# A change to a kernel

A Trainium2 kernel in Tile. Each change is traced through the code before it is run; then its result is given, and at the end why.

## The inputs

From the reference program:

~~~python
D_MODEL = 1024
BATCH = 1
SEQ = 2048
DEPTH = 1
CHUNK = 64
N_PREV_CHUNKS = 8
BAND = N_PREV_CHUNKS + 1
D_MIX = D_MODEL
HEAD_DIM = 64
ATTN_WIDTH = D_MIX // 2
N_ATTN_HEADS = ATTN_WIDTH // HEAD_DIM
CONV_WIDTH = D_MIX // 4
CONV_K = 3
POOL_WIDTH = D_MIX - ATTN_WIDTH - CONV_WIDTH
POOL_WINDOWS = (2, 4, 8, 16)
N_POOL_GROUPS = len(POOL_WINDOWS)
POOL_GROUP = POOL_WIDTH // N_POOL_GROUPS
REL_CLIP = 128
D_IN = 3 * ATTN_WIDTH + 3 * CONV_WIDTH + POOL_WIDTH
D_FF = 4 * D_MODEL
EPS = 1e-6
NEG_INF = -1e30
kernel_name = "hybrid_chunked_attn_conv_pool_trunk"
_drawn_inputs = setup_inputs
def setup_inputs(seed: int = 0) -> dict:
    key = jax.random.key(seed)
    ks = jax.random.split(key, 13)
    f32 = jnp.float32
    L = DEPTH
    x = jax.random.normal(ks[0], (BATCH, SEQ, D_MODEL), f32)
    norm1_g = 1.0 + 0.05 * jax.random.normal(ks[1], (L, D_MODEL), f32)
    w_in = jax.random.normal(ks[2], (L, D_MODEL, D_IN), f32) * D_MODEL ** -0.5
    q_norm_g = 1.0 + 0.05 * jax.random.normal(ks[3], (L, HEAD_DIM), f32)
    k_norm_g = 1.0 + 0.05 * jax.random.normal(ks[4], (L, HEAD_DIM), f32)
    rel_bias = 0.1 * jax.random.normal(ks[5], (L, N_ATTN_HEADS, 2 * REL_CLIP + 1), f32)
    conv_w = jax.random.normal(ks[6], (L, CONV_K, CONV_WIDTH), f32) * CONV_K ** -0.5
    pool_w = jax.random.normal(ks[7], (L, N_POOL_GROUPS, POOL_GROUP, POOL_GROUP), f32) * POOL_GROUP ** -0.5
    pool_scale = 0.5 + 0.1 * jax.random.normal(ks[8], (L, POOL_WIDTH), f32)
    w_out = jax.random.normal(ks[9], (L, D_MIX, D_MODEL), f32) * D_MIX ** -0.5
    norm2_g = 1.0 + 0.05 * jax.random.normal(ks[10], (L, D_MODEL), f32)
    w_mlp1 = jax.random.normal(ks[11], (L, D_MODEL, D_FF), f32) * D_MODEL ** -0.5
    w_mlp2 = jax.random.normal(ks[12], (L, D_FF, D_MODEL), f32) * D_FF ** -0.5
    return {"x": x, "norm1_g": norm1_g, "w_in": w_in, "q_norm_g": q_norm_g,
            "k_norm_g": k_norm_g, "rel_bias": rel_bias, "conv_w": conv_w,
            "pool_w": pool_w, "pool_scale": pool_scale, "w_out": w_out,
            "norm2_g": norm2_g, "w_mlp1": w_mlp1, "w_mlp2": w_mlp2}
def setup_inputs(seed=0):
    import zlib
    import numpy as np
    out = dict(_drawn_inputs(seed))
    spreads = {}
    factors = {'q_norm_g': 8.0, 'k_norm_g': 8.0, 'rel_bias': 8.0}
    for name, (base, spread) in spreads.items():
        noise = np.random.default_rng([zlib.crc32(name.encode()), seed]).standard_normal(out[name].shape)
        drawn = base * np.exp(spread * noise) if base else spread * noise
        out[name] = __import__('jax').numpy.asarray(drawn.astype(out[name].dtype))
    for name, factor in factors.items():
        out[name] = (out[name] * factor).astype(out[name].dtype)
    return out
~~~

## The kernel

This version passes the check below. Parts that the changes do not touch are left out, as marked.

~~~python
from contextlib import ExitStack
import concourse.bass as bass
import concourse.tile as tile
from concourse import mybir
from concourse.masks import make_identity
from concourse._compat import with_exitstack
F32 = mybir.dt.float32
F32R = mybir.dt.float32r
F16 = mybir.dt.float16
BF16 = mybir.dt.bfloat16
AF = mybir.ActivationFunctionType
ALU = mybir.AluOpType
AX = mybir.AxisListType
PSUM = bass.MemoryType.PSUM
DRAM = bass.MemoryType.DRAM
P = 128
D = 1024
S = 2048
H = 8
HD = 64
FF = 4096
EPS = 1e-6
NEG = -1e30
TB = 512
NB = S // TB
NT = TB // P
KT = D // P
TM = 1024
PSC = 16384.0
WOPS, RAWS, TMPS = 12, 7, 7
C_G1, C_G2, C_QG, C_KG, C_CW, C_PS, C_FB = 0, 8, 16, 17, 18, 24, 26
NCOL = 34
RATE, RATE0 = 0.95, 0.45
AHEAD = 1500
GAP = 0.0
CPW = lambda gp, ve, g, half: {"hi": gp.tensor_copy}
OPW = lambda gp, ve, g, half: {}
AHEADW = 2
TK, TY = 't', 't'
ORDERED = ("PE",)
LEAD = 2
EARLY = (0, 3, 5, 6)
WIN = (2, 4, 8, 16)
SPILLS = (6, 10, 14, 18)
WORDER = ("a11", "s2", "s3", "s1", "a12", "a22", "s4")
def follow(tc, ins, earlier):
    tc.add_manual_dep(ins, earlier, mybir.DependencyInfo(mybir.DependencyClass.NoSync, mybir.DependencyReason.DATA), reason="order")
class InOrder:
    def __init__(self, tc):
        nc = tc.nc
        self.tc, self.last = tc, {}
        self.engines = [{"PE": nc.tensor, "ACT": nc.scalar, "DVE": nc.vector, "POOL": nc.gpsimd}[e].engine for e in ORDERED]
        self.seen = len(nc.cur_bb.bb.instructions)
    def mark(self):
        new = self.tc.nc.cur_bb.bb.instructions[self.seen :]
        self.seen += len(new)
        for ins in new:
            if ins.engine in self.engines:
                if ins.engine in self.last:
                    follow(self.tc, ins, self.last[ins.engine])
                self.last[ins.engine] = ins.name
def weave(tc, main, side, rate):
    order, due = InOrder(tc), 0.0
    while True:
        with tc.high_priority(offset=AHEAD):
            n = next(main, None)
        if n is None:
            break
        order.mark()
        due += n * rate
        while due >= 1.0:
            next(side, None)
            order.mark()
            due -= 1.0
    for _ in side:
        order.mark()
@with_exitstack
def trunk(ctx, tc, xT, xN, cols, cinv, w_qkv, w_cp, w_out, w1, w1t, w2, nbias, pool_w, outT):
    nc = tc.nc
    sc, ve, te, gp, sy = nc.scalar, nc.vector, nc.tensor, nc.gpsimd, nc.sync
    const = ctx.enter_context(tc.tile_pool(name="const", bufs=1))
    dram = ctx.enter_context(tc.tile_pool(name="dram", bufs=1, space=DRAM))
    sm = ctx.enter_context(tc.tile_pool(name="sm", bufs=2))
    low, high = ExitStack(), ExitStack()
    psd = low.enter_context(tc.tile_pool(name="psd", bufs=2, space=PSUM))
    psa = high.enter_context(tc.tile_pool(name="psa", bufs=1, space=PSUM, side="right"))
    wraw = low.enter_context(tc.tile_pool(name="wraw", bufs=3))
    wsp = low.enter_context(tc.tile_pool(name="wsp", bufs=4))
    po = low.enter_context(tc.tile_pool(name="po", bufs=1))
    p1 = high.enter_context(tc.tile_pool(name="p1", bufs=1, side="right"))
    scr = high.enter_context(tc.tile_pool(name="scr", bufs=3, side="right"))
    hd = high.enter_context(tc.tile_pool(name="hd", bufs=2, side="right"))
    def pd(name, tag="d"):
        if tag == "d":
            return psd.tile([P, 512], F32, tag="d", name=name)
        return psa.tile([P, 512], F32, tag=tag, bufs=3 if tag == "t" else 1, name=name)
    def pbig(name, tag):
        return psa.tile([P, 2, 512], F32, tag=tag, bufs=1, name=name)
    ident = const.tile([P, P], F32, name="ident")
    make_identity(nc, ident)
    col = const.tile([P, NCOL], F32, name="col")
    sy.dma_start(col, cols)
    cin = const.tile([P, 2, 16], F32, name="cin")
    sy.dma_start(cin, cinv)
    ones = const.tile([P, 1], F32, name="ones")
    ve.memset(ones, 1.0)
    qgs = const.tile([P, 1], F32, name="qgs")
    ve.scalar_tensor_tensor(out=qgs, in0=col[:, C_QG : C_QG + 1], scalar=0.125, in1=col[:, C_KG : C_KG + 1], op0=ALU.mult, op1=ALU.mult)
    x2d = dram.tile([KT, P, S], F32, name="x2d")
    r2d = dram.tile([NB, P, TB], F32, name="r2d")
    bd = dram.tile([H, P, 640], F32, name="bd")
    kd = dram.tile([H, P, S], F32, name="kd")
    vd = dram.tile([2, H, P, NT * 2 * HD], F16, name="vd")
    def load_w(src, name, shape, hi=None, lo=None):
        raw = wraw.tile([P, 512], F32, tag="raw", name="r" + name)
        sy.dma_start(raw, src)
        w = wsp.tile([P, 2, 512], F32R, tag="w", name=name)
        (hi or sc.copy)(w[:, 0], raw)
        (lo or ve).tensor_tensor(out=w[:, 1], in0=raw, in1=w[:, 0].bitcast(F32), op=ALU.subtract)
        return w.rearrange("p s (a b) -> p s a b", a=shape)
    class Ahead:
        def __init__(self, loads):
            self.loads, self.ready = iter(loads), []
        def next(self):
            while len(self.ready) <= AHEADW:
                f = next(self.loads, None)
                if f is None:
                    break
                self.ready.append(f())
            return self.ready.pop(0)
    def mm3(out, ah, al, bh, bl, start, stop):
        te.matmul(out, ah, bh, start=start, stop=False)
        te.matmul(out, ah, bl, start=False, stop=False)
        te.matmul(out, al, bh, start=False, stop=stop)
    def rsqrt(pool, a, n, tag):
        s = pool.tile([P, n], F32, tag=tag + "s", name=tag + "s")
        sc.activation(s, a, AF.Sqrt)
        r = pool.tile([P, n], F32, tag=tag + "r", name=tag + "r")
        ve.reciprocal(r, s)
        t = pool.tile([P, n], F32, tag=tag + "t", name=tag + "t")
        ve.tensor_tensor(out=t, in0=r, in1=r, op=ALU.mult)
        ve.tensor_tensor(out=t, in0=t, in1=a, op=ALU.mult)
        ve.tensor_scalar(t, t, -0.5, 1.5, op0=ALU.mult, op1=ALU.add)
        ve.tensor_tensor(out=r, in0=r, in1=t, op=ALU.mult)
        return r
    def scratch(name):
        return scr.tile([P, 512], F32, tag="s", name=name)
    pw = p1.tile([P, 2, 2, P], F32R, name="pw")
    pwr = scratch("pwr")
    sy.dma_start(pwr[:, :256], pool_w)
    pwv = pwr[:, :256].rearrange("p (j n) -> p j n", j=2)
    sc.copy(pw[:, 0], pwv)
    ve.tensor_tensor(out=pw[:, 1], in0=pwv, in1=pw[:, 0].bitcast(F32), op=ALU.subtract)
    z = p1.tile([P, 2, 2 + TB], F32, name="z")
    uh = p1.tile([P, 2, 16 + TB], F32, name="uh")
    ve.memset(z[:, :, 0:2], 0.0)
    ve.memset(uh[:, :, 0:16], 0.0)
    def bias_tables():
        for h in range(H):
            t = hd.tile([P, 640], F32, tag="bias", bufs=2, name=f"bi{h}")
            ve.memset(t[:, :384], 0.0)
            ve.memset(t[64:128, 0:64], NEG)
            nb = scratch(f"nb{h}")
            sy.dma_start(nb[:, :256], nbias[h])
            ve.tensor_scalar(t[:, 384:640], nb[:, :256], col[:, C_FB + h : C_FB + h + 1], None, op0=ALU.subtract)
            ve.memset(t[0:64, 576:640], NEG)
            sy.dma_start(bd[h], t)
    def sumsq(acc, src, first, pool):
        if first:
            sc.activation(acc, src, AF.Square)
        else:
            q = pool.tile([P, 512], F32, tag="sq", bufs=1, name="sq")
            sc.activation(q, src, AF.Square)
            gp.tensor_tensor(out=acc, in0=acc, in1=q, op=ALU.add)
    def token_cols(acc, name):
        t = pd(name)
        for i in range(NT):
            te.matmul(t[:, i : i + 1], acc[:, i * P : (i + 1) * P], ones, start=True, stop=True)
        c = sm.tile([P, NT], F32, tag="ms", name=name + "c")
        ve.tensor_scalar(c, t[:, :NT], 1.0 / D, EPS, op0=ALU.mult, op1=ALU.add)
        return c
    def row_bcast(cs, name):
        t = pd(name)
        for i in range(NT):
            te.matmul(t[:, i * P : (i + 1) * P], cs[:, i : i + 1].broadcast_to([P, P]), ident, start=True, stop=True)
        return t
    vsc = const.tile([P, 2], F32, name="vsc")
    vacc = p1.tile([P, 512], F32, tag="acc", name="vacc")
    def power_above(p):
        big = const.tile(list(p.shape), F32, name=f"big{p.shape[1]}")
        r = const.tile(list(p.shape), F32, name=f"pow{p.shape[1]}")
        ve.tensor_scalar(big, p, 16777216.0, None, op0=ALU.mult)
        ve.tensor_tensor(out=r, in0=big, in1=p, op=ALU.add)
        ve.tensor_tensor(out=r, in0=r, in1=big, op=ALU.subtract)
        ve.tensor_tensor(out=r, in0=r, in1=p, op=ALU.max)
        ve.reciprocal(big, r)
        return r, big
    def value_norms(k):
        raw = scr.tile([P, 512], F32, tag="x", bufs=3, name=f"vw{k}")
        sy.dma_start(raw, w_qkv[2, k])
        g = col[:, C_G1 + k : C_G1 + k + 1]
        q = vacc if k == 0 else scr.tile([P, TB + 16], F32, tag="win", bufs=2, name=f"vq{k}")[:, :TB]
        sc.activation(q, raw, AF.Square, scale=g)
        if k:
            gp.tensor_tensor(out=vacc, in0=vacc, in1=q, op=ALU.add)
    def value_scale():
        t = pd("vn")
        te.matmul(t, ones.broadcast_to([P, P]), vacc, start=True, stop=True)
        m = const.tile([P, 1], F32, name="vm")
        ve.tensor_reduce(out=m, in_=t, axis=AX.X, op=ALU.max)
        ve.tensor_scalar(m, m, 1.05, 1e-30, op0=ALU.mult, op1=ALU.max)
        sc.activation(m, m, AF.Sqrt)
        r, inv = power_above(m)
        ve.tensor_scalar(vsc[:, 0:1], inv, 1024.0, None, op0=ALU.mult)
        ve.tensor_scalar(vsc[:, 1:2], r, 1.0 / (1024.0 * PSC), None, op0=ALU.mult)
    sq1 = const.tile([P, 64], F32, name="sq1")
    sq2 = const.tile([P, 64], F32, name="sq2")
    exps = []
    def paced(square):
        if exps:
            follow(tc, square.ins, exps[-1].ins.name)
    def survey():
        srcs = [w1t[i // 2, i % 2] for i in range(64)] + [w2[i // 16, (i // 2) % 8, i % 2] for i in range(64)]
        held = []
        def look():
            i, raw = held.pop(0)
            acc = (sq1, sq2)[i // 64][:, i % 64 : i % 64 + 1]
            paced(sc.activation(raw, raw, AF.Square, accum_out=acc))
        for i, src in enumerate(srcs):
            raw = scr.tile([P, 512], F32, tag="sv", bufs=4, name=f"{'prt'[2 * (i // 64)]}{i}")
            sy.dma_start(raw, src)
            held.append((i, raw))
            if i % 2:
                while len(held) > 2:
                    look()
                yield
        while held:
            look()
    surveyed = survey()
    g2s = const.tile([P, KT], F32, name="g2s")
    gpow = const.tile([P, 1], F32, name="gpow")
    sw = const.tile([P, 2], F32, name="sw")
    beta = const.tile([P, 1], F32, name="beta")
    def gain_scale():
        m = const.tile([P, 1], F32, name="mg")
        gg = const.tile([P, KT], F32, name="ggs")
        g = col[:, C_G2 : C_G2 + KT]
        ve.tensor_tensor(out=gg, in0=g, in1=g, op=ALU.mult)
        ve.tensor_reduce(out=m, in_=gg, axis=AX.X, op=ALU.max)
        t = pd("mg")
        te.matmul(t[:, :P], m.broadcast_to([P, P]), ident, start=True, stop=True)
        ve.tensor_reduce(out=m, in_=t[:, :P], axis=AX.X, op=ALU.max)
        ve.tensor_scalar(m, m, 1.05, 1e-30, op0=ALU.mult, op1=ALU.max)
        sc.activation(m, m, AF.Sqrt)
        r, inv = power_above(m)
        ve.tensor_copy(gpow, r)
        ve.tensor_scalar(g2s, g, inv, 256.0, op0=ALU.mult, op1=ALU.mult)
    def scales():
        for _ in surveyed:
            pass
        m = const.tile([P, 4], F32, name="m")
        cn = sm.tile([P, FF // P], F32, tag="ss", name="cn")
        ve.tensor_reduce(out=cn, in_=sq1.rearrange("p (f t) -> p f t", t=2), axis=AX.X, op=ALU.add)
        ve.tensor_reduce(out=m[:, 0:1], in_=cn, axis=AX.X, op=ALU.max)
        ve.tensor_reduce(out=m[:, 1:2], in_=sq2, axis=AX.X, op=ALU.max)
        t = pd("mx")
        for i in range(2):
            te.matmul(t[:, i * P : (i + 1) * P], m[:, i : i + 1].broadcast_to([P, P]), ident, start=True, stop=True)
        ve.tensor_reduce(out=m[:, 0:2], in_=t[:, : 2 * P].rearrange("p (i q) -> p i q", i=2), axis=AX.X, op=ALU.max)
        ve.tensor_scalar(m[:, 0:2], m[:, 0:2], 1.05, 1e-30, op0=ALU.mult, op1=ALU.max)
        p = const.tile([P, 2], F32, name="p")
        sc.activation(p, m[:, 0:2], AF.Sqrt)
        p, big = power_above(p)
        ve.tensor_scalar(sw, big, 8192.0, None, op0=ALU.mult)
        ve.tensor_tensor(out=m[:, 3:4], in0=p[:, 0:1], in1=gpow, op=ALU.mult)
        ve.tensor_tensor(out=m[:, 3:4], in0=m[:, 3:4], in1=m[:, 3:4], op=ALU.mult)
        ve.tensor_scalar(m[:, 3:4], m[:, 3:4], 2.0**-17, None, op0=ALU.mult)
        ve.tensor_tensor(out=beta, in0=m[:, 3:4], in1=p[:, 1:2], op=ALU.mult)
    xd = dram.tile([2, 4, 7, P, 1024], F16, name="xd")
    OPS = ("b11", "t2", "t3", "t1", "b21", "t4", "b22")
    def early_operands():
        rr = []
        for n in range(2):
            t = scr.tile([P, 512], F32, tag="x", bufs=3, name=f"er{n}")
            sy.dma_start(t, r2d[n])
            rr.append(t)
        for k in range(4):
            raw, q = {}, {}
            for half in range(2):
                for n in range(2):
                    raw[half, n] = scr.tile([P, 512], F32, tag="sv", bufs=4, name=f"e{k}_{half}{n}")
                    sy.dma_start(raw[half, n], x2d[k + 4 * half, :, n * 512 : n * 512 + 512])
            yield
            for half in range(2):
                for n in range(2):
                    kk, t = k + 4 * half, raw[half, n]
                    ve.scalar_tensor_tensor(out=t, in0=t, scalar=g2s[:, kk : kk + 1], in1=rr[n], op0=ALU.mult, op1=ALU.mult)
                    q[half, n] = t
                yield
            def put(src, op):
                t = scr.tile([P, 2, 512], F16, tag="pg", bufs=2, name=f"e{op}_{k}")
                sc.copy(t[:, 0], src)
                ve.tensor_tensor(out=t[:, 1], in0=src, in1=t[:, 0], op=ALU.subtract)
                sy.dma_start(xd[0, k, OPS.index(op)], t.rearrange("p a b -> p (a b)"))
            b11, b12, b21, b22 = q[0, 0], q[0, 1], q[1, 0], q[1, 1]
            put(b11, "b11")
            gp.tensor_tensor(out=b11, in0=b12, in1=b11, op=ALU.subtract)
            gp.tensor_tensor(out=b12, in0=b22, in1=b12, op=ALU.subtract)
            yield
            put(b21, "b21")
            put(b22, "b22")
            gp.tensor_tensor(out=b22, in0=b22, in1=b11, op=ALU.subtract)
            yield
            put(b11, "t1")
            put(b12, "t3")
            gp.tensor_tensor(out=b21, in0=b21, in1=b22, op=ALU.subtract)
            yield
            put(b22, "t2")
            put(b21, "t4")
            yield
    def block(b, prev_out):
        t0 = b * TB
        xgs = [p1.tile([P, 2, TB], F32R, tag="xg", bufs=KT, name=f"xg{b}_{k}") for k in range(KT)]
        def load_x(k):
            xr = scr.tile([P, 512], F32, tag="x", bufs=3, name=f"x{b}_{k}")
            sy.dma_start(xr, xT[k * P : (k + 1) * P, t0 : t0 + TB])
            g = col[:, C_G1 + k : C_G1 + k + 1]
            xg = xgs[k]
            sc.activation(xg[:, 0], xr, AF.Copy, scale=g)
            ve.scalar_tensor_tensor(out=xg[:, 1], in0=xr, scalar=g, in1=xg[:, 0].bitcast(F32), op0=ALU.mult, op1=ALU.subtract)
        sx = sm.tile([P, NT, 2], F32, tag="sx", name=f"sx{b}")
        def row_power(n):
            raw = scr.tile([P, 512], F32, tag="sv", bufs=4, name=f"xn{b}_{n}")
            sy.dma_start(raw, xN[4 * b + n // 2, n % 2])
            return n, raw
        def look_rows(n, raw):
            sc.activation(raw, raw, AF.Square, accum_out=sx[:, n // 2, n % 2 : n % 2 + 1])
        nrm = {}
        v = p1.tile([P, H, NT, 2, HD], F16, tag="v", name=f"v{b}")
        def project(c, also=lambda k: None):
            if c != 1:
                big = pbig(f"a{b}_{c}", "s")
                ac = [big[:, 0], big[:, 1]] + [pd(f"a{b}_{c}_{i}", "t") for i in range(2)]
            else:
                ac = [pd(f"a{b}_{c}_{i}", "dydt"[i]) for i in range(4)]
            rows = []
            for k in range(KT):
                if c == 0:
                    load_x(k)
                if c == 0:
                    rows.append(row_power(k))
                    if k > 1:
                        look_rows(*rows.pop(0))
                w = load_w(w_qkv[c, k], f"wq{b}_{c}_{k}", 1)
                if b == 0 and c == 1:
                    value_norms(k)
                for i in range(NT):
                    mm3(ac[i], xgs[k][:, 0, i * P : (i + 1) * P], xgs[k][:, 1, i * P : (i + 1) * P], w[:, 0, 0], w[:, 1, 0], k == 0, k == KT - 1)
                also(k)
            for r in rows:
                look_rows(*r)
            return ac
        acq = project(0)
        rstd, epsq = [], sm.tile([P, NT], F32, tag="epsq", name=f"epsq{b}")
        def row_stats():
            ms1 = sm.tile([P, NT], F32, tag="ms", name=f"ms1_{b}")
            ve.tensor_reduce(out=ms1, in_=sx, axis=AX.X, op=ALU.add)
            ve.tensor_scalar(ms1, ms1, 1.0 / D, EPS, op0=ALU.mult, op1=ALU.add)
            ve.tensor_scalar(epsq, ms1, EPS, None, op0=ALU.mult)
            rstd.append(rsqrt(sm, ms1, NT, "r1"))
        row_stats()
        def normalize(ac, nm):
            ss = sm.tile([P, NT, H], F32, tag="ss", name=f"ss{nm}{b}")
            for i in range(NT):
                q = scratch(f"sq{nm}{b}_{i}")
                sc.activation(q, ac[i], AF.Square)
                ve.tensor_reduce(out=ss[:, i], in_=q.rearrange("p (h d) -> p h d", h=H), axis=AX.X, op=ALU.add)
                ve.tensor_scalar(ss[:, i], ss[:, i], 1.0 / HD, epsq[:, i : i + 1], op0=ALU.mult, op1=ALU.add)
            f = rsqrt(sm, ss.rearrange("p t h -> p (t h)"), NT * H, "rq")
            o = p1.tile([P, NT, TB], F32, tag="n" + nm, name=f"n{nm}{b}")
            for i in range(NT):
                ve.tensor_tensor(
                    out=o[:, i].rearrange("p (h d) -> p h d", h=H),
                    in0=ac[i].rearrange("p (h d) -> p h d", h=H),
                    in1=f[:, i * H : (i + 1) * H].unsqueeze(2).broadcast_to([P, H, HD]),
# ... lines 386 to 388 left out
        def prep(hp):
            nat = {}
            for nm in "kq":
# ... lines 392 to 394 left out
                hi = hd.tile([P, TB], F32R, tag="nat", bufs=3, name=f"{nm}hi{b}_{hp}")
                lo = hd.tile([P, TB], F32R, tag="nat", bufs=3, name=f"{nm}lo{b}_{hp}")
# ... lines 397 to 409 left out
            for j in range(2):
# ... lines 411 to 413 left out
                kx = hd.tile([P, 2 * TB], F32R, tag="kx", bufs=2, name=f"kx{b}_{h}")
                first = 0 if b else TB
                sy.dma_start(kx[:, first:].bitcast(F32), kd[h, :, t0 - TB + first : t0 + TB])
                qs = hd.tile([P, TB], F32R, tag="qs", bufs=2, name=f"qs{b}_{h}")
                qx = hd.tile([P, TB], F32R, tag="qx", bufs=2, name=f"qx{b}_{h}")
# ... lines 419 to 422 left out
                if b:
                    vp = hd.tile([P, NT, 2, HD], F16, tag="vp", bufs=2, name=f"vp{b}_{h}")
                    sy.dma_start(vp.rearrange("p t s d -> p (t s d)"), vd[(b - 1) % 2, h])
                bi = hd.tile([P, 640], F32, tag="bias", bufs=2, name=f"b{b}_{h}")
# ... lines 427 to 437 left out
        def early():
            nrm["k"] = normalize(ack, "k")
            yield
            first.extend((yield from prep(0)))
            yield
        steps = early()
        acv = project(2, lambda k: next(steps) if k in EARLY else None)
        R = p1.tile([P, TB], F32, tag="acc", name=f"R{b}")
        vr = sm.tile([P, NT], F32, tag="vr", name=f"vr{b}")
# ... lines 447 to 456 left out
        mix = po.tile([P, 2, KT, TB], F32R, tag="mix", name=f"mix{b}")
        def scores(u, st):
# ... lines 459 to 471 left out
            sb = hd.tile([P, 640], F32, tag="sb", bufs=2, name=f"sb{b}_{h}_{i}")
            nmx = sm.tile([P, 1], F32, tag="nmx", bufs=4, name=f"nm{b}_{h}_{i}")
# ... lines 474 to 481 left out
        def flip(u, st, sb, lo_t, nk, vp):
            hp, j, i = u
            h = 2 * hp + j
            pp = hd.tile([P, 2, 640], F16, tag="pp", name=f"pp{b}_{h}_{i}")
            for c0, c1 in ((0, nk),) if nk <= 512 else ((0, 384), (384, nk)):
                pt = pd(f"pt{b}_{h}_{i}_{c0}", "t")
                n = c1 - c0
                for m in range(n // P):
                    te.transpose(pt[:, m * P : (m + 1) * P], sb[:, c0 + m * P : c0 + (m + 1) * P], ident)
                sc.activation(pp[:, 0, c0:c1], pt[:, :n], AF.Copy, scale=PSC)
                ve.scalar_tensor_tensor(out=pp[:, 1, c0:c1], in0=pt[:, :n], scalar=PSC, in1=pp[:, 0, c0:c1], op0=ALU.mult, op1=ALU.subtract)
            return u, st, pp, lo_t, nk // P, vp
        def values(u, st, pp, lo_t, nkt, vp):
# ... lines 495 to 498 left out
            for m in range(nkt):
                a = lo_t + m
                vv = vp[:, a] if a < 4 else v[:, h, a - 4]
                ms_ = slice(m * P, (m + 1) * P)
                for r, (pi, vi) in enumerate(((0, 0), (0, 1), (1, 0))):
                    te.matmul(st["y"][:, i, j], pp[:, pi, ms_], vv[:, vi], start=(m == 0 and r == 0), stop=(m == nkt - 1 and r == 2))
            if j == 1 and i == NT - 1:
                rl = sm.tile([P, NT, 2], F32, tag="rl", name=f"rl{b}_{hp}")
                ve.reciprocal(rl, st["l"])
                ve.tensor_scalar(rl, rl, vsc[:, 1:2], None, op0=ALU.mult)
                yn = hd.tile([P, NT, 2, HD], F32, tag="yn", bufs=1, name=f"yn{b}_{hp}")
                ve.tensor_tensor(out=yn, in0=st["y"], in1=rl.unsqueeze(3).broadcast_to([P, NT, 2, HD]), op=ALU.mult)
                return hp, yn
        def finish(hp, yn):
            yt = pd(f"yt{b}_{hp}", TY)
            for i in range(NT):
                te.transpose(yt[:, i * P : (i + 1) * P], yn[:, i].rearrange("p h d -> p (h d)"), ident)
            sc.copy(mix[:, 0, hp], yt)
            ve.tensor_tensor(out=mix[:, 1, hp], in0=yt, in1=mix[:, 0, hp].bitcast(F32), op=ALU.subtract)
        def attention(first):
# ... lines 519 to 522 left out
            for u in units + [None, None]:
                if u:
                    hp, j, i = u
                    if j == 0 and i == 0:
                        st = {"heads": ready}
                        st["l"] = sm.tile([P, NT, 2], F32, tag="l", name=f"l{b}_{hp}")
# ... lines 529 to 540 left out
                if u and j == 0 and hp < H // 2 - 1:
                    if i == 1:
                        steps = prep(hp + 1)
                    if i in (1, 2):
                        next(steps)
                        yield GAP
                    elif i == 3:
                        try:
                            next(steps)
                        except StopIteration as e:
                            ready = e.value
            finish(*done)
            yield 0
        def dense(g):
            t = pd(f"cp{b}_{g}")
            for half in range(2):
                w = weights.next()
                for kk in range(4):
                    k = half * 4 + kk
                    mm3(t, w[:, 0, kk], w[:, 1, kk], xgs[k][:, 0], xgs[k][:, 1], k == 0, k == KT - 1)
                    if kk % 2 and k < KT - 1:
                        yield
            return t
        def split(e, src):
            sc.copy(mix[:, 0, e], src)
            ve.tensor_tensor(out=mix[:, 1, e], in0=src, in1=mix[:, 0, e].bitcast(F32), op=ALU.subtract)
        def convpool():
            def windows(j):
# ... lines 569 to 573 left out
                for lev in range(levels):
                    o = scr.tile([P, n], F32, tag="win", bufs=2, name=f"w{b}_{j}_{lev}")
                    lo += w
                    r = slice(64, 128) if lev == levels - 1 else slice(0, 128)
                    gp.tensor_tensor(out=o[r, lo:], in0=prev[r, lo:], in1=prev[r, lo - w : n - w], op=ALU.add)
                    sums.append(o)
                    prev, w = o, 2 * w
                mh = scr.tile([P, 2, TB], F32R, tag="mh", bufs=1, name=f"mh{b}_{j}")
# ... lines 582 to 586 left out
                    if b == 0:
                        ve.tensor_tensor(out=m[r, 0:16], in0=ws[r, 16:32], in1=cin[r, j], op=ALU.mult)
                        ve.tensor_tensor(out=m[r, 0:16], in0=m[r, 0:16], in1=u[r, 16:32], op=ALU.subtract)
                sc.copy(mh[:, 0], m)
                ve.tensor_tensor(out=mh[:, 1], in0=m, in1=mh[:, 0].bitcast(F32), op=ALU.subtract)
                return mh
            def mapped(j, mh):
                t = pd(f"pl{b}_{j}")
                mm3(t, pw[:, 0, j], pw[:, 1, j], mh[:, 0], mh[:, 1], True, True)
                g = col[:, C_PS + j : C_PS + j + 1]
                sc.activation(mix[:, 0, 6 + j], t, AF.Copy, scale=g)
                ve.scalar_tensor_tensor(out=mix[:, 1, 6 + j], in0=t, scalar=g, in1=mix[:, 0, 6 + j].bitcast(F32), op0=ALU.mult, op1=ALU.subtract)
            def conv():
                for j in range(2):
                    t = yield from dense(3 * j)
                    hs = scratch(f"hs{b}_{j}")
                    ve.tensor_tensor(out=hs, in0=t, in1=R, op=ALU.mult)
                    yield
                    t = yield from dense(3 * j + 1)
                    gs = scratch(f"gs{b}_{j}")
                    ve.tensor_tensor(out=gs, in0=t, in1=R, op=ALU.mult)
                    if b:
                        ve.tensor_copy(z[:, j, 0:2], z[:, j, TB : TB + 2])
                    ve.tensor_tensor(out=z[:, j, 2:], in0=hs, in1=gs, op=ALU.mult)
                    yy = scratch(f"yc{b}_{j}")
                    cw = [col[:, C_CW + 2 * i + j : C_CW + 2 * i + j + 1] for i in range(3)]
                    sc.activation(yy, z[:, j, 0:TB], AF.Copy, scale=cw[0])
                    ve.scalar_tensor_tensor(out=yy, in0=z[:, j, 1 : TB + 1], scalar=cw[1], in1=yy, op0=ALU.mult, op1=ALU.add)
                    ve.scalar_tensor_tensor(out=yy, in0=z[:, j, 2 : TB + 2], scalar=cw[2], in1=yy, op0=ALU.mult, op1=ALU.add)
                    yield
                    t = yield from dense(3 * j + 2)
                    gb = scratch(f"gb{b}_{j}")
                    ve.tensor_tensor(out=gb, in0=t, in1=R, op=ALU.mult)
                    ve.tensor_tensor(out=yy, in0=yy, in1=gb, op=ALU.mult)
                    split(4 + j, yy)
                    yield
            for j in range(2):
                t = yield from dense(6 + j)
                if b:
                    ve.tensor_copy(uh[:, j, 0:16], uh[:, j, TB : TB + 16])
                ve.tensor_tensor(out=uh[:, j, 16:], in0=t, in1=R, op=ALU.mult)
                yield
            steps = conv()
            for j in range(2):
                mh = windows(j)
                for _ in range(8):
                    next(steps)
                    yield
                mapped(j, mh)
            yield from steps
        acc2 = po.tile([P, TB], F32, tag="acc2", name=f"acc2{b}")
        halves = [(d, half) for d in range(KT) for half in (1, 0)]
        if b == NB - 1:
            halves[1:3] = halves[2:0:-1]
        out_loads = [lambda d=d, half=half: load_w(w_out[d, half], f"wo{b}_{d}_{half}", 4, **OPW(gp, ve, d, half)) for d, half in halves]
        def outproj(weights):
            ts = {}
            for d, half in halves:
                if half:
                    ts[d] = pd(f"o{b}_{d}")
                t = ts[d]
                w = weights.next()
                for kk in range(4):
                    k = half * 4 + kk
                    mm3(t, w[:, 0, kk], w[:, 1, kk], mix[:, 0, k], mix[:, 1, k], half == 1 and kk == 0, half == 0 and kk == 3)
                    if kk == 1 or (kk == 3 and half == 1):
                        yield
                if half == 0:
                    xr = po.tile([P, 512], F32, tag="xo", bufs=2, name=f"xo{b}_{d}")
                    sy.dma_start(xr, xT[d * P : (d + 1) * P, t0 : t0 + TB])
                    ve.tensor_tensor(out=xr, in0=xr, in1=t, op=ALU.add)
                    sy.dma_start(x2d[d, :, t0 : t0 + TB], xr)
                    sumsq(acc2, xr, d == 0, po)
                    yield
        def stats():
            for _ in range(3):
                yield
            ms2 = token_cols(acc2, f"ms2_{b}")
            for _ in range(4):
                yield
            r2 = rsqrt(sm, ms2, NT, "r1")
            rb2 = row_bcast(r2, f"rb2{b}")
            r2s = po.tile([P, 512], F32, tag="sq", bufs=1, name=f"r2s{b}")
            sc.copy(r2s, rb2)
            sy.dma_start(r2d[b], r2s)
            yield
        def pace(steps):
            for n, _ in enumerate(steps):
                if n % 5 < 2:
                    next(surveyed, None)
                yield
        cp_order = (6, 7, 0, 1, 2, 3, 4, 5)
        cp_loads = [lambda g=g, half=half: load_w(w_cp[g, half], f"wc{b}_{g}_{half}", 4, **CPW(gp, ve, g, half)) for g in cp_order for half in range(2)]
        prev_loads, prev_outproj, prev_stats = prev_out
        weights = Ahead(prev_loads + cp_loads)
        def side():
            yield from prev_outproj(weights)
            c = convpool()
            for _ in prev_stats():
                next(c)
                yield
            ahead = early_operands() if b == NB - 1 else iter(())
            for _ in c:
                next(ahead, None)
                yield
            for _ in ahead:
                yield
        weave(tc, attention(first), pace(side()), RATE if b else RATE0)
        return out_loads, outproj, stats
    prev_out = ([], lambda w: (), lambda: ())
    for b in range(NB):
        prev_out = block(b, prev_out)
    scales()
    high.close()
    pm0 = ctx.enter_context(tc.tile_pool(name="pm0", bufs=2, space=PSUM, side="right"))
    xp = ctx.enter_context(tc.tile_pool(name="xp", bufs=28, side="right"))
    wp = ctx.enter_context(tc.tile_pool(name="wp", bufs=WOPS, side="right"))
    rp = ctx.enter_context(tc.tile_pool(name="rp", bufs=RAWS, side="right"))
    sp = ctx.enter_context(tc.tile_pool(name="sp", bufs=TMPS, side="right"))
    def tmp(name):
        return sp.tile([P, 512], F32, tag="t", name=name)
    def split16(src, pool, tag, name, scale=None):
        t = pool.tile([P, 2, 512], F16, tag=tag, name=name)
        if scale is None:
            sc.copy(t[:, 0], src)
            ve.tensor_tensor(out=t[:, 1], in0=src, in1=t[:, 0], op=ALU.subtract)
        else:
            sc.activation(t[:, 0], src, AF.Copy, scale=scale)
            ve.scalar_tensor_tensor(out=t[:, 1], in0=src, scalar=scale, in1=t[:, 0], op0=ALU.mult, op1=ALU.subtract)
        return t
    def weight_sums(srcs, scale, nm):
        raws = []
        for i, src in enumerate(srcs):
            t = rp.tile([P, 512], F32, tag="r", name=f"r{i}_{nm}")
            sy.dma_start(t, src)
            raws.append(t)
        a11, a12, a21, a22 = raws
        s1 = rp.tile([P, 512], F32, tag="r", name=f"s1_{nm}")
        mk = lambda src, op: split16(src, wp, "w", f"{op}_{nm}", scale)
        o = {}
        gp.tensor_tensor(out=s1, in0=a21, in1=a22, op=ALU.add)
        o["a11"] = mk(a11, "a11")
        gp.tensor_tensor(out=a21, in0=a11, in1=a21, op=ALU.subtract)
        o["a12"] = mk(a12, "a12")
        o["s1"] = mk(s1, "s1")
        gp.tensor_tensor(out=s1, in0=s1, in1=a11, op=ALU.subtract)
        o["a22"] = mk(a22, "a22")
        o["s3"] = mk(a21, "s3")
        gp.tensor_tensor(out=a12, in0=a12, in1=s1, op=ALU.subtract)
        o["s2"] = mk(s1, "s2")
        o["s4"] = mk(a12, "s4")
        return o
    def data_sums(b11, b12, b21, b22, mk, nm):
        o = {}
        o["b11"] = mk(b11, "b11")
        t1 = tmp("t1" + nm)
        gp.tensor_tensor(out=t1, in0=b12, in1=b11, op=ALU.subtract)
        gp.tensor_tensor(out=b12, in0=b22, in1=b12, op=ALU.subtract)
        o["b21"] = mk(b21, "b21")
        o["b22"] = mk(b22, "b22")
        gp.tensor_tensor(out=b22, in0=b22, in1=t1, op=ALU.subtract)
        o["t1"] = mk(t1, "t1")
        o["t3"] = mk(b12, "t3")
        gp.tensor_tensor(out=b21, in0=b21, in1=b22, op=ALU.subtract)
        o["t2"] = mk(b22, "t2")
        o["t4"] = mk(b21, "t4")
        return o
    def product(bank, w, xs, start):
        n = len(xs)
        for q in range(n):
            for i, (a, c) in enumerate(((0, 0), (0, 1), (1, 0))):
                te.matmul(bank, w[:, a, q * P : (q + 1) * P], xs[q][:, c], start=start and q == 0 and i == 0, stop=q == n - 1 and i == 2, skip_group_check=not start)
    def prepare(tb, k, mk):
        rr = []
        for n in range(2):
            t = tmp(f"rr{tb}_{k}_{n}")
            sy.dma_start(t, r2d[2 * tb + n])
            rr.append(t)
        q = []
        for kk in (k, k + 4):
            for n in range(2):
                t0 = tb * TM + n * 512
                t = rp.tile([P, 512], F32, tag="r", name=f"x2_{tb}_{kk}_{n}")
                sy.dma_start(t, x2d[kk, :, t0 : t0 + 512])
                ve.scalar_tensor_tensor(out=t, in0=t, scalar=g2s[:, kk : kk + 1], in1=rr[n], op0=ALU.mult, op1=ALU.mult)
                q.append(t)
        return data_sums(*q, mk, f"x{tb}_{k}")
    def prepare_spill(tb, k):
        def mk(src, op):
            t = split16(src, wp, "w", f"y{op}_{tb}_{k}")
            sy.dma_start(xd[tb, k, OPS.index(op)], t.rearrange("p a b -> p (a b)"))
        prepare(tb, k, mk)
    def reload_steps(tb, out):
        for i, op in enumerate(OPS):
            for k in range(4):
                t = xp.tile([P, 2, 512], F16, tag="x", name=f"z{op}_{tb}_{k}")
                sy.dma_start(t.rearrange("p a b -> p (a b)"), xd[tb, k, i])
                out[k][op] = t
            yield
    def reload(tb):
        out = [{} for _ in range(4)]
        for _ in reload_steps(tb, out):
            pass
        return out
    NC = 4
    NU = FF // 256 // NC
    wd = dram.tile([2, NC, 4, len(WORDER), P, 1024], F16, name="wd")
    def load(u):
# ... lines 795 to 797 left out
        if tb:
            o = {}
            for n, op in enumerate(WORDER):
                o[op] = wp.tile([P, 2, 512], F16, tag="w", name=f"{op}_{nm}")
# ... lines 802 to 806 left out
        else:
            o = weight_sums([w2[c, i, 0], w2[c, i, 1], w2[c, i + 4, 0], w2[c, i + 4, 1]], sw[:, 1:2], nm)
        for n, op in enumerate(WORDER):
            sy.dma_start(kept[n], o[op].rearrange("p a b -> p (a b)"))
        return o
    units = [(kind, tb, c, i) for tb in range(S // TM) for c in range(NC) for kind in "ud" for i in range(4)]
    X = [{} for _ in range(4)]
    steps = reload_steps(0, X)
    for n, _ in enumerate(prev_out[1](Ahead(prev_out[0]))):
        if n == 8:
            nxt = load(units[0])
        if n > 8 and n % 3 == 2:
            next(steps, None)
    for _ in steps:
        pass
    for _ in prev_out[2]():
        pass
    low.close()
    pm1 = ctx.enter_context(tc.tile_pool(name="pm1", bufs=2, space=PSUM))
    ap = ctx.enter_context(tc.tile_pool(name="ap", bufs=1))
    fp = ctx.enter_context(tc.tile_pool(name="fp", bufs=28))
    def bank(i, nm):
        return (pm1 if i == 3 else pm0).tile([P, 512], F32, tag=f"b{i}", name=f"b{i}_{nm}")
# ... lines 830 to 837 left out
        ve.tensor_tensor(out=u2, in0=b[1], in1=u2, op=ALU.add)
        product(b[2], w["s3"], xs("t3"), True)
        u3 = tmp("u3" + nm)
        ve.tensor_tensor(out=u3, in0=b[2], in1=u2, op=ALU.add)
        product(b[3], w["s1"], xs("t1"), True)
        ve.tensor_tensor(out=u3, in0=b[3], in1=u3, op=ALU.add)
# ... lines 844 to 846 left out
        ve.tensor_tensor(out=c21, in0=b[2], in1=u2, op=ALU.add)
        product(b[3], w["s4"], xs("b22"), False)
        ve.tensor_tensor(out=u2, in0=b[3], in1=u2, op=ALU.add)
# ... lines 850 to 854 left out
    def down(u, w, F, acc):
        _, tb, c, dp = u
# ... lines 857 to 860 left out
        def add(a, bk, fresh=False):
            if fresh and c == 0:
                sc.copy(a, bk)
            else:
                ve.tensor_tensor(out=a, in0=a, in1=bk, op=ALU.add)
# ... lines 866 to 881 left out
        for a in (a22, a12, a21):
            gp.tensor_tensor(out=a, in0=a, in1=u2, op=ALU.add)
        for a, dh, n in ((c11, 0, 0), (a22, 1, 1), (a21, 1, 0), (a12, 0, 1)):
            d, t0 = dp + 4 * dh, tb * TM + n * 512
# ... lines 886 to 891 left out
    for n, u in enumerate(units):
# ... lines 893 to 898 left out
        if kind == "u":
            if i == 0:
                F = []
                if c == 0:
                    acc = ap.tile([P, 5, 4, 512], F32, tag="acc", name=f"acc{tb}")
# ... lines 904 to 906 left out
        else:
            down(u, w, F, acc)
            if c == NC - 1 and i == 3 and tb == 0:
                X = Xn
def kernel(**inputs):
    import numpy as np
    import concourse.bacc as bacc
    from concourse.bass_utils import run_bass_kernel_spmd
    a = {k: np.asarray(v) for k, v in inputs.items()}
    f32 = np.float32
# ... lines 917 to 923 left out
    def pack_cols(w, ncol):
        k, n = w.shape
        return np.ascontiguousarray(w.reshape(k // 512, 4, 128, n // 128, 128).transpose(3, 0, 2, 1, 4)).reshape(n // 128, k // 512, 128, 512)
# ... lines 927 to 934 left out
    cols[:, C_QG] = np.tile(a["q_norm_g"][0], 2)
    cols[:, C_KG] = np.tile(a["k_norm_g"][0], 2)
# ... lines 937 to 968 left out
    args = {n: nc.dram_tensor(n, v.shape, mybir.dt.from_np(v.dtype), kind="ExternalInput").ap() for n, v in arrays.items()}
    args["outT"] = nc.dram_tensor("outT", (D, S), F32, kind="ExternalOutput").ap()
# ... lines 971 to 975 left out
~~~

## The check

Each version is built for the chip and then run in the instruction-level simulator with its race detector on. The run must end, and the outputs must be finite and agree with the reference within bounds. A version can fail by a data race, a semaphore race, a deadlock, NaN or inf, wrong values, a read of memory that it has not written, or a refusal by the build. The simulator fills memory that was never written with NaN and refuses most reads of bytes that still belong to an earlier tile. Tile gives a tile its slot at its first write; tiles of one tag take their slots in the order in which the code first writes them, while other ready work may be reordered; a deadlock over slots is found when the kernel is built.

## Change 1, to the kernel above

~~~diff
--- before.py
+++ after.py
@@ -132,16 +132,17 @@
         te.matmul(out, ah, bh, start=start, stop=False)
         te.matmul(out, ah, bl, start=False, stop=False)
         te.matmul(out, al, bh, start=False, stop=stop)
+    I32 = mybir.dt.int32
     def rsqrt(pool, a, n, tag):
-        s = pool.tile([P, n], F32, tag=tag + "s", name=tag + "s")
-        sc.activation(s, a, AF.Sqrt)
+        h = pool.tile([P, n], I32, tag=tag + "h", name=tag + "h")
+        ve.tensor_scalar(h, a.bitcast(I32), 1, None, op0=ALU.arith_shift_right)
         r = pool.tile([P, n], F32, tag=tag + "r", name=tag + "r")
-        ve.reciprocal(r, s)
+        ve.tensor_scalar(r.bitcast(I32), h, -1, 0x5F3759DF, op0=ALU.mult, op1=ALU.add)
         t = pool.tile([P, n], F32, tag=tag + "t", name=tag + "t")
-        ve.tensor_tensor(out=t, in0=r, in1=r, op=ALU.mult)
-        ve.tensor_tensor(out=t, in0=t, in1=a, op=ALU.mult)
-        ve.tensor_scalar(t, t, -0.5, 1.5, op0=ALU.mult, op1=ALU.add)
-        ve.tensor_tensor(out=r, in0=r, in1=t, op=ALU.mult)
+        for _ in range(3):
+            ve.scalar_tensor_tensor(out=t, in0=r, scalar=-0.5, in1=r, op0=ALU.mult, op1=ALU.mult)
+            ve.tensor_tensor(out=t, in0=t, in1=a, op=ALU.mult)
+            ve.scalar_tensor_tensor(out=r, in0=t, scalar=1.5, in1=r, op0=ALU.add, op1=ALU.mult)
         return r
     def scratch(name):
         return scr.tile([P, 512], F32, tag="s", name=name)
@@ -294,7 +295,7 @@
             for half in range(2):
                 for n in range(2):
                     kk, t = k + 4 * half, raw[half, n]
-                    ve.scalar_tensor_tensor(out=t, in0=t, scalar=g2s[:, kk : kk + 1], in1=rr[n], op0=ALU.mult, op1=ALU.mult)
+                    paced(ve.scalar_tensor_tensor(out=t, in0=t, scalar=g2s[:, kk : kk + 1], in1=rr[n], op0=ALU.mult, op1=ALU.mult))
                     q[half, n] = t
                 yield
             def put(src, op):
@@ -672,22 +673,25 @@
             yield
         def pace(steps):
             for n, _ in enumerate(steps):
-                if n % 5 < 2:
+                if n % 5 in (0, 3):
                     next(surveyed, None)
                 yield
         cp_order = (6, 7, 0, 1, 2, 3, 4, 5)
         cp_loads = [lambda g=g, half=half: load_w(w_cp[g, half], f"wc{b}_{g}_{half}", 4, **CPW(gp, ve, g, half)) for g in cp_order for half in range(2)]
         prev_loads, prev_outproj, prev_stats = prev_out
         weights = Ahead(prev_loads + cp_loads)
-        def side():
+        def main_side():
             yield from prev_outproj(weights)
             c = convpool()
             for _ in prev_stats():
                 next(c)
                 yield
+            yield from c
+        def side():
             ahead = early_operands() if b == NB - 1 else iter(())
-            for _ in c:
-                next(ahead, None)
+            for n, _ in enumerate(main_side()):
+                if n % 3 == 2:
+                    next(ahead, None)
                 yield
             for _ in ahead:
                 yield
~~~

### Trace

1. The diff, hunk by hunk.
   - `rsqrt`: ACT `Sqrt`, DVE `reciprocal` and one Newton step become an int32 shift, a multiply-add on the bit pattern, and three Newton steps. The `sm` tag `...s` (F32) goes and `...h` (int32, [P, n]) comes; `...r` and `...t` stay.
   - `early_operands`: the product into `sv` tiles gets an order edge from `paced`.
   - `pace`: survey steps move from n%5 in {0,1} to {0,3}.
   - `side`: outproj, stats and convpool move to `main_side`. In the last block `early_operands` starts at n=2 of the whole side stream, one step in three. It touches `scr` tags `x` (3), `sv` (4), `pg` (2), and DRAM `x2d`, `r2d`, `xd`.

2. Seed arithmetic. `h = bits(a) >> 1`, both sides 4-byte in SBUF. The Trainium skill's page on DVE scalar operands and raw-bit mode gives raw bits to bit-vector operations, with a raw immediate, so an integer 1 shifts by one. For a=1.0, 0x3F800000 becomes 0x1FC00000, about 5.33e8. The printed lines do not show how the builder encodes the Python int; a small doubt stays.

3. Is the second operation harmed by the fp32 ALU? `h * -1 + 0x5F3759DF` has operands above 2^24. h is rounded to a spacing of 32 near 5.3e8, and the constant and result (about 1.06e9) to spacings of 128 and 64. An error of some 200 units in the bit pattern of r is a relative error near 2e-5, against the seed's own 3.4%. The result stays positive and below 2^31. The rounding costs nothing that matters.

4. Newton steps. `t = (r*-0.5)*r`, `t = t*a`, `r = (t+1.5)*r`, which is r(1.5 - 0.5ar²). Relative error goes 3.4e-2, 1.8e-3, 5e-6, then fp32 rounding. That matches the old result's quality. The arguments are positive: `ms1` and `ms2` add EPS, and `ss` adds `epsq`, which is positive. NaN or a wrong root would need a zero or negative argument, which does not arise.

5. Does every tile have a writer before it is read? h is written by the shift, r through its int32 bitcast by the next instruction, t by the first loop instruction. The bitcast names the same bytes, and all these operations are on DVE with dependencies tracked by tile. In-place `out=t, in0=t` and `out=r, in1=r` cover exactly the same elements. Tag sizes are those of the removed `s` tile, so `sm` does not grow.

6. Survey count. Side yields: outproj gives 2+2 per d, so 32. Stats gives 8, each also taking one from convpool. Convpool has eight `dense` of 3 yields plus 8 more, 32. Block 0 has 32 yields, blocks 1 and 2 have 32+8+24=64. New survey calls: block 0, n=0,3,...,28,30, is 13; blocks 1 and 2, 24 plus n=60 and 63, 26 each. Sum 65. The survey yields 64 times and the 65th call runs `while held: look()`. It therefore finishes at n=63 of block 2, with nothing in `sv` held into block 3. Even otherwise `scales()` drains it.

7. Early reads of DRAM. In block 3 they load `r2d[0]`, `r2d[1]` and `x2d[..., 0:1024]`. Block 0's outproj and stats are written in block 1's side stream, block 1's in block 2's. Both come before block 3. While they run, block 2's outproj writes `x2d[d, :, 1024:1536]` and its stats write `r2d[2]`: disjoint. The Trainium skill's DMA page says DMAs are unordered without a completion wait; tile records the DRAM write-to-read dependencies on `x2d` and `r2d` and waits for them.

8. `g2s` has its writer in `gain_scale`, whose call is in left-out lines. The old version also read it in block 3's side stream, only later. The exact call place cannot be settled here. It uses `pd`, and does not appear in any printed side generator.

9. Can slots deadlock? `sv`: block 3's `row_power` tiles are all consumed by `for r in rows: look_rows(*r)` before weaving. e0 fills four slots; its last readers are the puts of `t1`, `t3`, `t2`, `t4`, all emitted before k=1 loads. `x`: the two `rr` tiles hold two of three slots, and the printed users of `x` in block 3, `load_x`, run earlier in `project(0)`. `pg`: each put frees its slot after its own DMA. None of these tags is needed by PE, so PE order cannot close a circle.

10. Does the new `paced` edge close one? It points from an already emitted exp to a later DVE instruction. It is NoSync across ACT and DVE, so it fixes scheduling order only and no data rests on it. The exp needs attention tiles (`sb`, PSUM `t`/`s`), none freed by early work. The left-out lines of `scores` fill `exps`; the return object of the DVE call must have `.ins`, as the ACT one does in the same helper.

11. Early stream length: 1+2+1+1+1+1=7 yields per k, 28 in all. In 64 main yields n=2,5,...,62 gives 21 calls, so k=0,1,2 finish. The remaining seven come in `for _ in ahead`. All `xd[0]` writes are therefore emitted before `high.close()` and before `reload_steps(0, X)` reads them.

12. In-place chain in `early_operands`: `put(b11)` reads before gp overwrites b11; b12, b22 and b21 keep their order. Only the yields around them mix with other work, and the tiles are private to the generator.

13. Weighing. No fault was found on a printed line. The riskiest new access is the early read of `x2d` and `r2d` beside block 2's outproj. It is closed by `for b in range(NB)` with each block's side stream finished in `weave` (`for _ in side`), and by the disjoint column ranges. Remaining doubt is the encoding of the integer immediate, which would show as wrong values, and the cross-engine order edge at build. The forecast is a pass.

Verdict before the run: it passes the check (chance of passing: 85 in 100).

### Result

The version passed the check.

## Why change 1 passed

A near version was refused by the build:

~~~text
AssertionError: tensor_scalar on nc.gpsimd: op0=pow and op1=bypass must each be one of bypass, add, subtract, mult, max, min, is_equal, is_gt, is_ge, is_le, is_lt, the Pool engine's TENSOR_SCALAR op set (neuron-cc: NCC_IXCG966 "Instruction engine check failed (Pool)"; a bit-vector op pair is a Vector-engine-only form there, NCC_IBIR766). not_equal and the bit-vector ops run on nc.vector.tensor_scalar; divide, pow, mod and abs_max on neither engine's tensor_scalar
  line 699, in trunk: prev_out = block(b, prev_out)
  line 369, in block: row_stats()
  line 368, in row_stats: rstd.append(rsqrt(sm, ms1, NT, "r1"))
  line 137, in rsqrt: gp.tensor_scalar(r, a, -0.5, None, op0=ALU.pow)
~~~

From that version to this one:

~~~diff
--- before.py
+++ after.py
@@ -133,9 +133,12 @@
         te.matmul(out, ah, bl, start=False, stop=False)
         te.matmul(out, al, bh, start=False, stop=stop)
+    I32 = mybir.dt.int32
     def rsqrt(pool, a, n, tag):
+        h = pool.tile([P, n], I32, tag=tag + "h", name=tag + "h")
+        ve.tensor_scalar(h, a.bitcast(I32), 1, None, op0=ALU.arith_shift_right)
         r = pool.tile([P, n], F32, tag=tag + "r", name=tag + "r")
-        gp.tensor_scalar(r, a, -0.5, None, op0=ALU.pow)
+        ve.tensor_scalar(r.bitcast(I32), h, -1, 0x5F3759DF, op0=ALU.mult, op1=ALU.add)
         t = pool.tile([P, n], F32, tag=tag + "t", name=tag + "t")
-        for _ in range(2):
+        for _ in range(3):
             ve.scalar_tensor_tensor(out=t, in0=r, scalar=-0.5, in1=r, op0=ALU.mult, op1=ALU.mult)
             ve.tensor_tensor(out=t, in0=t, in1=a, op=ALU.mult)
@@ -208,5 +211,5 @@
         ve.tensor_reduce(out=m, in_=t, axis=AX.X, op=ALU.max)
         ve.tensor_scalar(m, m, 1.05, 1e-30, op0=ALU.mult, op1=ALU.max)
-        gp.tensor_scalar(m, m, 0.5, None, op0=ALU.pow)
+        sc.activation(m, m, AF.Sqrt)
         r, inv = power_above(m)
         ve.tensor_scalar(vsc[:, 0:1], inv, 1024.0, None, op0=ALU.mult)
@@ -250,5 +253,5 @@
         ve.tensor_reduce(out=m, in_=t[:, :P], axis=AX.X, op=ALU.max)
         ve.tensor_scalar(m, m, 1.05, 1e-30, op0=ALU.mult, op1=ALU.max)
-        gp.tensor_scalar(m, m, 0.5, None, op0=ALU.pow)
+        sc.activation(m, m, AF.Sqrt)
         r, inv = power_above(m)
         ve.tensor_copy(gpow, r)
@@ -268,5 +271,5 @@
         ve.tensor_scalar(m[:, 0:2], m[:, 0:2], 1.05, 1e-30, op0=ALU.mult, op1=ALU.max)
         p = const.tile([P, 2], F32, name="p")
-        gp.tensor_scalar(p, m[:, 0:2], 0.5, None, op0=ALU.pow)
+        sc.activation(p, m[:, 0:2], AF.Sqrt)
         p, big = power_above(p)
         ve.tensor_scalar(sw, big, 8192.0, None, op0=ALU.mult)
~~~

The rewritten `rsqrt` could most easily have broken in its seed. The shift stands alone: `ve.tensor_scalar(h, a.bitcast(I32), 1, None, op0=ALU.arith_shift_right)`. The arithmetic is a separate `mult`/`add` instruction on `nc.vector`.

The Trainium skill's page on DVE scalar operands gives raw bits and a raw immediate to bit-vector operations. The second instruction computes in fp32. For 1.0 its rounding is at most 16 + 64 + 32 = 112 units of the bit pattern, about 7e-6 relative. That is small beside the seed's own few percent, and three Newton steps remove both.

The near version took its seed from `gp.tensor_scalar(r, a, -0.5, None, op0=ALU.pow)`. The builder refused it at the first `row_stats()`. The deciding rule comes from the message: `pow` is outside the Pool TENSOR_SCALAR set and is on neither engine's `tensor_scalar`, while bit-vector operations run on `nc.vector.tensor_scalar`.

The three other `gp` `pow` lines, in `value_scale`, `gain_scale` and `scales`, break the same rule, though the message names only the first. They return to `sc.activation(..., AF.Sqrt)`.

The earlier start of `early_operands` stays safe because it reads `r2d[0]`, `r2d[1]` and columns 0 to 1023 of `x2d`. The outproj and stats running beside it write `r2d[2]` and columns 1024 to 1535. The seed on the chip: not run.

The trace in hindsight. The forecast was right. Steps 2 to 4 decided it, with step 7 for the moved reads. Recounts hold: 32 and 64 yields, 13 + 26 + 26 = 65 survey calls, 7 × 4 = 28 early yields, 21 calls.

Step 9 is false in "None of these tags is needed by PE": `load_x` reads tag `x` to fill `xgs`, which `mm3` uses. In block 3 that ends in `project(0)`, before the weave, so its conclusion stands.

No step asked whether `arith_shift_right` is allowed on the engine that runs it, which is where the near version's seed failed. Steps 8 and 10 rested on left-out lines. The pass settles, for the simulator, the immediate's encoding, the `.ins` of the DVE call and the new edge.

To carry over. When a root is replaced by a bit-pattern seed or `pow`, check that each `tensor_scalar` operation is in the set of the engine that runs it. Then check that fp32 rounding of the large integers stays far below what the Newton steps correct.
